# A change to a kernel

A Trainium2 kernel in raw Bass. Each change is traced through the code before it is run; then its result is given, and at the end why.

## The inputs

From the reference program:

~~~python
D_MODEL = 2048
BATCH = 1
SEQ = 256
DEPTH = 2
MEM_LEN = 256
EPS = 1e-6
GDN_HEADS = 8
GDN_DK = 128
GDN_DV = 128
GDN_CONV = 4
GDN_CHUNK = 64
LRU_WIDTH = D_MODEL // 2
LRU_BLOCKS = 8
LRU_BLOCK = LRU_WIDTH // LRU_BLOCKS
LRU_CONV = 4
LRU_C = 8.0
SWA_HEADS = 32
SWA_KV_HEADS = 8
SWA_GROUP = SWA_HEADS // SWA_KV_HEADS
SWA_HD = 64
SWA_WINDOW = 128
SWA_BLOCK = 128
ROPE_THETA = 10000.0
X_HEADS = 4
X_HD = 128
D_FF = 5632
FFN_CONV = 3
GDN_QK = GDN_HEADS * GDN_DK
GDN_V = GDN_HEADS * GDN_DV
GDN_QKV = 2 * GDN_QK + GDN_V
HYB_SIZES = (GDN_QKV, GDN_V, GDN_HEADS, GDN_HEADS, LRU_WIDTH, LRU_WIDTH)
HYB_IN = GDN_QKV + GDN_V + 2 * GDN_HEADS + 2 * LRU_WIDTH
HYB_MIX = GDN_V + LRU_WIDTH
SWA_Q = SWA_HEADS * SWA_HD
SWA_KV = SWA_KV_HEADS * SWA_HD
SWA_SIZES = (SWA_Q, SWA_KV, SWA_KV)
SWA_IN = SWA_Q + 2 * SWA_KV
X_INNER = X_HEADS * X_HD
N_EVEN = (DEPTH + 1) // 2
N_ODD = DEPTH // 2
kernel_name = 'hybrid_gdn_rglru_swa_trunk'
~~~

The reference program's inputs, by name, type and shape:

~~~text
x: float32 [1, 256, 2048]
mem: float32 [1, 256, 2048]
positions: int32 [1, 256]
norm_mix: float32 [2, 2048]
norm_cross: float32 [2, 2048]
norm_mem: float32 [2, 2048]
norm_ffn: float32 [2, 2048]
xq_w: float32 [2, 2048, 512]
xkv_w: float32 [2, 2048, 1024]
xo_w: float32 [2, 512, 2048]
xq_norm: float32 [2, 128]
xk_norm: float32 [2, 128]
ffn_in_w: float32 [2, 2048, 11264]
ffn_conv_w: float32 [2, 3, 5632]
ffn_conv_b: float32 [2, 5632]
ffn_out_w: float32 [2, 5632, 2048]
hyb_in_w: float32 [1, 2048, 6160]
hyb_out_w: float32 [1, 2048, 2048]
gdn_conv_w: float32 [1, 4, 3072]
gdn_a_log: float32 [1, 8]
gdn_dt_bias: float32 [1, 8]
gdn_norm: float32 [1, 128]
lru_conv_w: float32 [1, 4, 1024]
lru_conv_b: float32 [1, 1024]
lru_wr: float32 [1, 8, 128, 128]
lru_br: float32 [1, 1024]
lru_wi: float32 [1, 8, 128, 128]
lru_bi: float32 [1, 1024]
lru_lambda: float32 [1, 1024]
swa_in_w: float32 [1, 2048, 3072]
swa_out_w: float32 [1, 2048, 2048]
swa_q_norm: float32 [1, 64]
swa_k_norm: float32 [1, 64]
swa_sinks: float32 [1, 32]
~~~

## The kernel

This version passes the check below. Parts that the changes do not touch are left out, as marked.

~~~python
import math
from contextlib import ExitStack
import numpy as np
import concourse.bass as bass
from concourse import mybir
F32 = mybir.dt.float32
F32R = mybir.dt.float32r
I32 = mybir.dt.int32
ALU = mybir.AluOpType
ACT = mybir.ActivationFunctionType
AX = mybir.AxisListType
P = 128
TOK = 256
TT = TOK // P
D = 2048
KT = D // P
DEPTH = 2
EPS = 1e-6
HEADS = 8
DK = 128
CHUNK = 64
NCHUNK = TOK // CHUNK
CONV = 4
# ... lines 24 to 29 left out
F_FF = 5632
FT = F_FF // P
# ... lines 32 to 37 left out
PAIRS = HEADS // 2
# ... lines 39 to 44 left out
XQ = [MIXOUT[0] + 32, 0]
# ... lines 46 to 49 left out
SWKV = FFN[0] + FFN_PIECES
# ... lines 51 to 73 left out
    row, col = i[:, None], i[None, :]
    same = row // CHUNK == col // CHUNK
# ... lines 76 to 105 left out
PCOL = {}
for _name, _rows in PARAMS:
    PCOL[_name] = sum(r for _, r in PARAMS[:len(PCOL)])
PARAM_ROWS = sum(r for _, r in PARAMS)
# ... lines 110 to 118 left out
        self.first, self.per, self.loop = self.count, per, i * per
# ... lines 120 to 122 left out
def trunk(nc, a, out):
    ctx = ExitStack()
    with ctx:
        def sb(name, shape, dt=F32, scope=ctx):
            return scope.enter_context(nc.sbuf_tensor(name, shape, dt))
# ... lines 128 to 136 left out
        par = sb("par", [P, PARAM_ROWS])
        rstd = sb("rstd", [P, TOK])
# ... lines 139 to 144 left out
        cols = sb("gdn_cols", [P, 6, 16])
        rowp = sb("gdn_rows", [P, 2, 8])
# ... lines 147 to 151 left out
        ident, ones = c_("ident"), c_("ones")
        wr = kvm[:, 0:1024].rearrange("p (b j) -> p b j", b=8)
        wi = kvm[:, 1024:2048].rearrange("p (b j) -> p b j", b=8)
        eps_col, lnq_col, lnhalf_col, one_col = (ldiv[:, k:k + 1] for k in range(4))
        prow = stage[:].rearrange("p a b -> p (a b)")[:, 0:PARAM_TILES * P].rearrange("p (t c) -> p t c", c=P)
# ... lines 157 to 163 stand in the diff
        with s0:
            x_tok = sb("x_tok", [P, TT, D], scope=s0)
        beta, gg, gc, bexp, kds = (small[:, 16 * k:16 * k + 16] for k in (0, 1, 2, 3, 3))
        s1 = ExitStack()
        with s1:
            pads = sb("conv_pads", [P, 2, 2, TOK + 3], scope=s1)
            qb = sb("q_buf", [P, 512], scope=s1)
            kb = sb("k_buf", [P, 512], scope=s1)
            vbuf = sb("v_buf", [P, 512], scope=s1)
            zs = sb("z_silu", [P, 512], scope=s1)
            W4 = sb("gdn_work", [P, 4, 512], scope=s1)
            kbe = sb("k_beta_exp", [P, 512], scope=s1)
            kdec = sb("k_dec", [P, 512], scope=s1)
            vb = sb("v_beta", [P, 512], scope=s1)
            LT = sb("LT", [P, 512], scope=s1)
            Ufull = sb("U_blocks", [P, 512], scope=s1)
# ... lines 180 to 186 stand in the diff
            xc = sb("lru_x", [P, 512], scope=s1)
            rt = sb("lru_r", [P, 512], scope=s1)
            it = sb("lru_i", [P, 512], scope=s1)
            l2 = sb("lru_l2", [P, 512], scope=s1)
            l1, gl_, osq = vbuf[:], kb[:], usb[:]
            msq = [qb[:], W4[:, 3, :]]
            ba_rows = usb[0:16, 0:TOK]
            x_ss, x_total, x_log, x_err = lp[:, 0, 0:8], lp[:, 1, 0:2], lp[:, 1, 2:4], lp[:, 1, 4:6]
        s2 = ExitStack()
        with s2:
# ... lines 197 to 209 left out
            with s3:
                gpad = sb("ffn_pad", [P, 1, 2, TOK + 2], scope=s3)
                gcv = sb("ffn_conv", [P, 1, 512], scope=s3)
# ... lines 213 to 239 left out
        xk = [m[:, 0:1024].rearrange("p (h m) -> p h m", h=X_HEADS) for m in (kvm, kvm1)]
        xv = [m[:, 1024:2048].rearrange("p (t h d) -> p t h d", t=TT, h=X_HEADS) for m in (kvm, kvm1)]
        SW = ctx.enter_context(nc.psum_tensor("stream", [P, 4, 512], F32))
        BK = ctx.enter_context(nc.psum_tensor("bank", [P, 4, 512], F32))
        ST = [SW[:, i, :] for i in range(2)]
        B = [BK[:, i, :] for i in range(4)] + [SW[:, i, :] for i in (2, 3)]
        def wide(gi):
            s = 2 - 2 * (gi % 2)
            return SW[:, s:s + 2, :]
        def x_bank(g):
# ... lines 250 to 272 left out
        ba_split, ba_done, ba_copied, ba_turned = sem("ba_split"), sem("ba_done"), sem("ba_copied"), sem("ba_turned")
        ln_in, ln_out, g_ready, gc_done, cols_in, cols_out = (sem(n) for n in (
# ... lines 275 to 278 left out
        kt_scaled, vT_done, vb_ready = sem("k_scaled"), sem("v_transposed"), sem("v_beta_ready")
        lx_done, x_masked, tu_done, tu_ready = sem("LX_done"), sem("X_masked"), sem("TU_done"), sem("TU_ready")
        uw_done, u_ready, w_ready = sem("uw_done"), sem("u_ready"), sem("w_ready")
        ws_done, vn_ready, os_done, s_ready = sem("wS_done"), sem("v_new_ready"), sem("oS_done"), sem("state_ready")
        o_sq, o_ss, o_r, gdn_out = sem("o_squared"), sem("o_sumsq"), sem("o_rstd_ready"), sem("gdn_out")
# ... lines 284 to 322 left out
        GROUP = stage_groups()
# ... lines 324 to 447 left out
        def _(act):
            link = Link(act, act_link)
            f = nc.scalar.activation
            def two(ap):
                return ap.rearrange("p (k c) -> p k c", k=2)
# ... lines 453 to 487 left out
            def x_hi(g):
# ... lines 489 to 491 left out
                src = x_bank(g)
# ... lines 493 to 495 left out
                nc.scalar.copy(xT[:, 2 * g:2 * g + 2, :], two(src[:])).then_inc(xt_copied, 1)
# ... lines 497 to 511 left out
            f(rtok[:], x_log, ACT.Exp, scale=-0.5).then_inc(rstd_guess, 1)
            split(5)
            def gates(t):
# ... lines 515 to 521 stand in the diff
                if t == 10:
                    tables(LN_EXP)
                    act.wait_ge(cols_in, 1)
                    f(cols[:, 3, :], cols[:, 2, :], ACT.Exp).then_inc(cols_out, 1)
                    f(cols[:, 4, :], cols[:, 1, :], ACT.Exp).then_inc(cols_out, 1)
            def head_square(ni, g, src, dst):
# ... lines 528 to 530 left out
                f(dst, src, ACT.Square).then_inc(n_sq, 1)
            def head_rstd(ni, bank, dst, width):
# ... lines 533 to 535 left out
                tables(LN_EXP)
                link(f(dst, bank, ACT.Ln, bias=eps_col, scale=1.0 / width))
# ... lines 538 to 549 stand in the diff
                    act.wait_ge(silu_done, 3 * p + 2)
                    if p:
                        act.wait_ge(uw_done, p)
                    f(W4[:, 0, :], qb[:], ACT.Square).then_inc(qk_sq, 1)
                    f(W4[:, 1, :], kb[:], ACT.Square).then_inc(qk_sq, 1)
                if t == 9:
# ... lines 556 to 559 left out
                    f(W4[:, 2, :], W4[:, 2, :], ACT.Exp, scale=-0.5, bias=lnq_col).then_inc(qk_r, 1)
                    f(W4[:, 3, :], W4[:, 3, :], ACT.Exp, scale=-0.5).then_inc(qk_r, 1)
                if t == 11:
                    act.wait_ge(dmin, p + 1)
                    f(W4[:, 3, 0:TOK], W4[:, 3, 0:TOK], ACT.Exp).then_inc(dexp, 1)
                    f(vb[:], B[1][:], ACT.Exp).then_inc(dexp, 1)
                    f(egl[:], B[1][:, CHUNK - 1::CHUNK], ACT.Exp).then_inc(dexp, 1)
# ... lines 567 to 570 left out
                if t in (4 if p else 3, 7, 14):
# ... lines 572 to 574 left out
                    for i in () if p == 0 and j == 0 else (0, 1) if p == 0 and j == 1 else (j,):
                        buf = (qb, kb, vbuf)[i]
                        act.wait_ge(conv_done, 3 * p + i + 1)
                        f(buf[:], buf[:], ACT.Silu).then_inc(silu_done, 1)
# ... lines 579 to 588 stand in the diff
                    f(zs[:], zs[:], ACT.Silu).then_inc(z_ready, 1)
                if t == lru_tick(p):
# ... lines 591 to 600 left out
                if t == lru_tick(p) + 1:
                    act.wait_ge(la_ready, p + 1)
                    f(l2[:], rt[:], ACT.Tanh, scale=-1.0).then_inc(lru_ln, 1)
# ... lines 604 to 606 left out
            def gdn_tail(p, t):
                if t == 0:
# ... lines 609 to 611 left out
                    nc.scalar.copy(wsb[:], B[3][:]).then_inc(w_ready, 1)
# ... lines 613 to 616 left out
                    f(rt[:], rt[:], ACT.Exp).then_inc(lru_ln, 1)
                    f(l1, l2[:], ACT.Ln, bias=one_col).then_inc(lru_ln, 1)
                    f(l2[:], l2[:], ACT.Ln, scale=2.0, bias=ldiv[:, 4:5]).then_inc(lru_ln, 1)
                if t == 1:
                    act.wait_ge(lru_dif, p + 1)
                    f(l2[:], l2[:], ACT.Exp, scale=0.5, bias=lnhalf_col).then_inc(lru_root, 1)
                if t == 7:
                    act.wait_ge(os_done, 4 * p + 4)
                    f(osq, B[5][:], ACT.Square).then_inc(o_sq, 1)
                if t == 8:
                    act.wait_ge(o_ss, p + 1)
                    tables(LN_EXP)
                    link(f(ro[:], B[4][:], ACT.Ln, bias=eps_col, scale=1.0 / DK))
                    f(ro[:], ro[:], ACT.Exp, scale=-0.5).then_inc(o_r, 1)
            def mem_quarter(layer, j):
                if layer == 0:
                    act.wait_ge(pieces_done, MEM[0] - 4 + j + 1)
                    act.wait_ge(mT_done, j + 1)
                    for g in (2 * j, 2 * j + 1):
                        for b in range(2):
                            k = 2 * g + b
                            last = nc.scalar.activation(h[:, k, 0, :], mem_bank(0, g)[:, b * TOK:b * TOK + TOK], ACT.Copy,
                                                        scale=pcol("norm_mem", k))
# ... lines 640 to 643 left out
                else:
                    act.wait_ge(pieces_done, XQ[0] + 4 + j + 1)
                    act.wait_ge(mT_done, 4 + j + 1)
                    for g in (2 * j, 2 * j + 1):
                        for b in range(2):
                            k = 2 * g + b
                            last = nc.scalar.activation(h[:, k, 0, :], mem_bank(1, g)[:, b * TOK:b * TOK + TOK], ACT.Copy,
                                                        scale=pcol("norm_mem", KT + k))
                        last.then_inc(h_hi, 1)
            def mem_side(layer, t):
# ... lines 654 to 659 left out
                if t in (12, 16):
                    act.wait_ge(xvT, 2 * layer + g - 2)
                    nc.scalar.copy(xv[layer][:, :, 2 * (g - 3):2 * (g - 3) + 2, :],
                                   B[1][:].rearrange("p (t h d) -> p t h d", t=TT, h=2)).then_inc(xv_ready, 1)
# ... lines 664 to 683 left out
            def cross(layer):
                def exps(h):
                    act.wait_ge(xneg, 4 * layer + h + 1)
                    for u in range(2):
                        last = f(xp[:, h % 2, u * TOK:u * TOK + TOK], x_scores(layer, h)[:, u * TOK:u * TOK + TOK], ACT.Exp,
                                 scale=xrq[:, 2 * h + u:2 * h + u + 1], bias=xmx[:, h, 2 + u:3 + u], accum_out=xmx[:, h, 4 + u:5 + u])
# ... lines 690 to 695 left out
                def scale(j):
# ... lines 697 to 871 left out
        def _(dve):
            link = Link(dve, dve_link)
            v = nc.vector
            def split(n, i=0):
# ... lines 876 to 879 left out
                v.tensor_tensor(wlo[:, k], raw[:, n % NRAW], whi[:, k].bitcast(F32), ALU.subtract).then_inc(lo_split, 1)
            def two(ap):
                return ap.rearrange("p (k c) -> p k c", k=2)
            def evac_scaled(dst, start, gi, n, i=0, rows=rstd):
                dve.wait_ge(pieces_done, n + 1 + 8 * i)
                r = rows[:].unsqueeze(1).to_broadcast([P, 2, TOK])
                bank = B[4] if gi in (GROUP[XQ[0]], GROUP[SWKV]) else ST[gi % 2]
                v.tensor_tensor(dst, two(bank[:]), r, ALU.mult).then_inc(group_evac, 1)
# ... lines 888 to 891 left out
            def refine_rows(phase):
                dve.wait_ge(rstd_guess, phase + 1)
                mem = phase == S_PHASE["mem0"]
                refine((rstd_m if mem else rstd)[:], rtmp[:], B[5 if mem else 0][:, 0:TOK], D).then_inc(rstd_ready, 1)
                dve.wait_ge(rstd_ready, phase + 1)
            def split_act(dst, src, done):
                link(v.tensor_copy(act_[:, dst, 0, :], src))
                v.tensor_tensor(act_[:, dst, 1, :], src, act_[:, dst, 0, :].bitcast(F32), ALU.subtract).then_inc(done, 1)
            def split_h(g, src, gain, k):
# ... lines 901 to 904 left out
                for b in range(2):
                    s = src[:, b * TOK:b * TOK + TOK]
# ... lines 907 to 916 stand in the diff
                                               par[:, col(taps - 1, b)], par[:, bias(b)], ALU.mult, ALU.add)
# ... lines 918 to 925 stand in the diff
            last.then_inc(consts_set, 1)
            def param_tile(i):
# ... lines 928 to 931 left out
                v.tensor_copy(par[:, j * P + skip:j * P + n], B[3 + i % 2][:, skip:n]).then_inc(par_ready, 1)
# ... lines 933 to 941 left out
            for q in range(4):
# ... lines 943 to 945 left out
                if q == 2:
                    dve.wait_ge(ba_loaded, 16)
                    link(v.tensor_copy(wbah[:], wba[:]))
                    v.tensor_tensor(wbal[:], wba[:], wbah[:].bitcast(F32), ALU.subtract).then_inc(ba_split, 1)
# ... lines 950 to 953 left out
            v.tensor_reduce(x_total, x_ss.rearrange("p (t q) -> p t q", t=TT), AX.X, ALU.add).then_inc(rtok_sum, 1)
# ... lines 955 to 957 left out
            for t in range(TT):
                last = v.tensor_scalar(rtmp[:, t * P:t * P + P], ident, rtok[:, t:t + 1], None, ALU.mult)
            last.then_inc(diag_ready, 1)
# ... lines 961 to 976 stand in the diff
                if t == 6:
                    dve.wait_ge(ln_out, 3)
                    link(v.tensor_scalar(lp[:, 3, :], lp[:, 1, :], 2.0, None, ALU.add))
# ... lines 980 to 982 left out
                if t == 7:
                    link(v.tensor_scalar(lp[:, 5, :], lp[:, 4, :], 1.0 / 17, None, ALU.mult))
                    for m in (15, 13, 11, 9, 7, 5, 3):
                        link(v.scalar_tensor_tensor(lp[:, 5, :], lp[:, 5, :], 1.0 / m, lp[:, 4, :], ALU.add, ALU.mult))
# ... lines 987 to 996 stand in the diff
                    dve.wait_ge(gc_done, 1)
                    link(v.tensor_copy(gc, B[4][:, 256:272]))
                    link(v.tensor_copy(cols[:, 1, :], gc))
                    v.tensor_tensor(cols[:, 2, :], B[4][:, 272:288], gc, ALU.subtract).then_inc(cols_in, 1)
                if t == 11:
                    dve.wait_ge(cols_out, 2)
                    link(v.tensor_tensor(bexp, cols[:, 4, :], beta, ALU.mult))
                    link(v.tensor_scalar(lruc[:, 2, :], lp[:, 4, 16:24], -4.0, None, ALU.mult))
                    link(v.tensor_scalar(lruc[:, 0, :], par[:, PCOL["lru_br"]:PCOL["lru_br"] + 8], 0.5, None, ALU.mult))
                    link(v.tensor_scalar(lruc[:, 1, :], par[:, PCOL["lru_bi"]:PCOL["lru_bi"] + 8], 0.5, None, ALU.mult))
# ... lines 1007 to 1013 stand in the diff
                    link(last)
            def state_update(p, t):
                c = t // 2
                dve.wait_ge(os_done, 4 * p + c + 1)
# ... lines 1018 to 1024 stand in the diff
                n = HYB + PAIR_TICKS * p + t
                j, gi = t // 4, 6 * p + t // 4
                r4 = lambda ap: ap.rearrange("p (u i) -> p u i", u=4)
                mask = lambda name: c_(name, CHUNK).unsqueeze(1).to_broadcast([P, 4, CHUNK])
                X, T, U = (W4[:, k, 0:TOK] for k in range(3))
# ... lines 1030 to 1049 stand in the diff
                    v.tensor_tensor(qb[:], qb[:], W4[:, 2, :], ALU.mult)
                    last = v.tensor_tensor(kb[:], kb[:], W4[:, 3, :], ALU.mult)
                    last.then_inc(qk_n, 1)
                if t == 12:
# ... lines 1054 to 1058 left out
                    v.tensor_tensor(qd[:], qb[:], vb[:], ALU.mult).then_inc(lt_ready, 1)
                if t == 13:
# ... lines 1061 to 1064 left out
                    v.tensor_tensor(r4(U), mask("ident64"), r4(U), ALU.subtract).then_inc(tu_ready, 1)
                if t in (3, 7, 13):
                    if t == 13:
                        j, gi, n = 2, gi - 1, n - 2
                    if p:
                        if j < 2:
                            dve.wait_ge(lt_ready, p)
                        else:
                            dve.wait_ge(vT_done, p)
# ... lines 1074 to 1088 left out
                if t >= 15 and t % 2:
                    dve.wait_ge(tu_done, 5 * p + level)
                    dve.wait_ge(tu_ready, 6 * p + level)
                    if level < 5:
                        v.tensor_tensor(W4[:, 1:3, 0:TOK], W4[:, 1:3, 0:TOK], two(B[3][:]), ALU.subtract).then_inc(tu_ready, 1)
                    else:
                        for c in range(2):
                            rows, o = slice(CHUNK * c, CHUNK * c + CHUNK), CHUNK * c
# ... lines 1097 to 1099 left out
                if t == 15:
                    if p:
                        dve.wait_ge(gdn_out, p)
                    evac_scaled(two(zs[:]), HYB, gi, n)
                if t == 19:
# ... lines 1105 to 1111 stand in the diff
                    for b in range(2):
                        s = slice(b * TOK, b * TOK + TOK)
# ... lines 1114 to 1117 left out
            def hyb_tail(p, t):
                if t == 0:
                    dve.wait_ge(uw_done, p + 1)
                    v.tensor_copy(usb[:], B[2][:]).then_inc(u_ready, 1)
                    dve.wait_ge(u_ready, p + 1)
                if t == 1:
                    dve.wait_ge(os_done, 4 * p + 1)
# ... lines 1125 to 1139 stand in the diff
                    mem_quarter(0, 3)
                    refine_rows(S_PHASE["mem0"])
                if t == 0:
                    dve.wait_ge(lru_ln, 4 * p + 4)
                    v.tensor_tensor(l2[:], l2[:], l1, ALU.subtract).then_inc(lru_dif, 1)
# ... lines 1145 to 1153 left out
                if t == (3 if p == PAIRS - 1 else 4):
                    dve.wait_ge(gate_out, p + 1)
                    link(v.tensor_tensor(xc[:], xc[:], gl_, ALU.mult))
                    split_act(slice(8 + 2 * p, 10 + 2 * p), two(xc[:]), lru_out)
                if t == 8:
                    dve.wait_ge(o_r, p + 1)
                    dve.wait_ge(z_ready, p + 1)
                    link(v.tensor_tensor(ro[:], B[5][:], ro[:], ALU.mult))
                    link(v.scalar_tensor_tensor(ro[:], ro[:], pcol("gdn_norm", 0), zs[:], ALU.mult, ALU.mult))
                    split_act(slice(2 * p, 2 * p + 2), two(ro[:]), gdn_out)
            def mem_quarter(layer, j):
                if layer == 0:
                    dve.wait_ge(pieces_done, MEM[0] - 4 + j + 1)
# ... lines 1167 to 1175 left out
            for p in range(PAIRS):
                for t in range(PAIR_TICKS):
# ... lines 1178 to 1180 left out
                        gates(t)
                    if p or t > 2:
# ... lines 1183 to 1192 stand in the diff
                        hyb_front(p, t)
                    if p:
# ... lines 1195 to 1214 left out
            def head_norm(ni, src, r, s, bank, dst, gain):
                dve.wait_ge(n_r, ni + 1)
                link(refine(r[:], s[:], bank[:], X_HD))
                v.scalar_tensor_tensor(dst, two(src[:]), gain, two(r[:]), ALU.mult, ALU.mult).then_inc(n_out, 1)
# ... lines 1219 to 1230 left out
            def cross(layer):
# ... lines 1232 to 1243 left out
                def scale(j):
# ... lines 1245 to 1251 left out
            def ffn(layer):
# ... lines 1253 to 1255 left out
                for c, size, tile, n, g0 in ffn_parts(layer):
                    cw = PCOL["ffn_conv_w"] + 3 * FT * layer + tile
                    cb = PCOL["ffn_conv_b"] + FT * layer + tile
                    done = (tile // 2) + layer * (FT // 2)
                    with dve.Fori(0, size // 2) as i:
                        link.start(i, 6)
                        for t in range(8):
                            split(n + t + AHEAD, i)
                            if t in (3, 7):
                                dve.wait_ge(ffn_right, 2 * done + t // 4 + 1 + 2 * i)
                                both = wide(g0 + t // 4)
                                v.tensor_tensor(two(frt[:, t // 4]), both[:, :, 0:TOK], two(frt[:, t // 4]), ALU.add).then_inc(group_evac, 1)
                                dve.wait_ge(group_evac, g0 + t // 4 + 1 + 2 * i)
# ... lines 1269 to 1275 stand in the diff
                                link(v.tensor_tensor(two(gcv[:, 0]), two(gcv[:, 0]),
                                                     rstd[:].unsqueeze(1).to_broadcast([P, 2, TOK]), ALU.mult))
# ... lines 1278 to 1284 left out
                    for g in range(8):
# ... lines 1286 to 1291 left out
                        v.tensor_tensor(x2, both[:, :, 0:TOK], x2, ALU.add).then_inc(group_evac, 1)
# ... lines 1293 to 1316 left out
            def common(layer):
# ... lines 1318 to 1333 left out
                negmax, norm, outp, scale = cross(layer)
# ... lines 1335 to 1494 left out
        def _(pe):
            mm = nc.tensor.matmul
            def two(ap):
                return ap.rearrange("p (k c) -> p k c", k=2)
            def transpose(o, i):
                return nc.tensor.transpose(o, i, ident)
# ... lines 1501 to 1519 left out
            def wide_piece(n, gi, q, kts, i, src=h, last_q=3):
# ... lines 1521 to 1524 left out
                bank = wide(gi)
# ... lines 1526 to 1534 left out
            def tick(start, t, src, quarters=4, ready=None, between=None):
# ... lines 1536 to 1538 left out
                bank = B[4] if start in (XQ[0], SWKV) and g == 0 else None
# ... lines 1540 to 1584 left out
            def gates(t):
                if t < 2:
                    x_turn(t + 2)
                if t == 3:
# ... lines 1589 to 1598 left out
                    pe.wait_ge(diag_ready, 1)
                    mm(B[0][:, 0:TOK], ones, rtmp[:], start=True, stop=True).then_inc(ss_done, 1)
# ... lines 1601 to 1608 stand in the diff
                    pe.wait_ge(c_loaded, 16)
                    mm(B[4][:, 256:272], c_("tri"), gg, start=True, stop=True)
                    mm(B[4][:, 272:288], c_("chunk"), gg, start=True, stop=True).then_inc(gc_done, 1)
# ... lines 1612 to 1616 left out
            def chunks(bank, o, lhs, rhs):
                for u in range(4):
                    for c in range(2):
                        rows, s = slice(CHUNK * c, CHUNK * c + CHUNK), slice(u * CHUNK, u * CHUNK + CHUNK)
# ... lines 1621 to 1630 stand in the diff
                    for c in range(2):
                        rows, s = slice(CHUNK * c, CHUNK * c + CHUNK), slice(u * CHUNK, u * CHUNK + CHUNK)
                        last = mm(bank[rows, s], src[rows, s], ident[rows, rows], start=True, stop=True)
                return last
            def hyb_front(p, t):
                X, T, U = (W4[:, k, 0:TOK] for k in range(3))
                if t == 9:
                    pe.wait_ge(qk_sq, 2 * p + 2)
                    mm(B[0][:], ones, W4[:, 0, :], start=True, stop=True)
                    mm(B[1][:], ones, W4[:, 1, :], start=True, stop=True).then_inc(qk_ss, 1)
                if t == 11:
                    pe.wait_ge(qk_n, p + 1)
                    if p == 0:
# ... lines 1644 to 1651 stand in the diff
                            for c in range(2):
                                rows = slice(CHUNK * c, CHUNK * c + CHUNK)
# ... lines 1654 to 1656 left out
                if t == 13:
                    pe.wait_ge(lt_ready, p + 1)
                    chunk_turns(B[2], LT).then_inc(lx_done, 1)
                level = (t - 12) // 2
                if t >= 14 and t % 2 == 0:
                    pe.wait_ge(tu_ready, 6 * p + level)
                    chunks(B[2], 0, LT, T).then_inc(lx_done, 1)
# ... lines 1664 to 1666 left out
                        chunks(B[3], 0, U, X)
                    chunks(B[3], TOK, X, U).then_inc(tu_done, 1)
# ... lines 1669 to 1677 stand in the diff
                    pe.wait_ge(vb_ready, p + 1)
                    for w_, bank in ((wr, B[0]), (wi, B[1])):
# ... lines 1680 to 1683 left out
            def hyb_tail(p, t):
                if t == 0:
# ... lines 1686 to 1688 left out
                    for u in range(4):
                        s = slice(u * P, u * P + P)
                        mm(B[2][:, s], Ufull[:, s], vb[:, s], start=True, stop=True)
                        last = mm(B[3][:, s], kbe[:, s], Ufull[:, s], start=True, stop=True)
# ... lines 1693 to 1726 stand in the diff
                    mm(B[4][:], ones, osq, start=True, stop=True).then_inc(o_ss, 1)
            def mem_sums(j):
                for g in (2 * j, 2 * j + 1):
                    sum_squares("mem0", g, msq, B[5])
            def mem_quarter(layer, j):
                if layer and j % 2:
# ... lines 1733 to 1739 left out
                elif layer == 0:
                    pe.wait_ge(ri_tanh, PAIRS)
                    pe.wait_ge(gdn_out, PAIRS - 1)
# ... lines 1743 to 2101 left out
~~~

## The check

Each version is built for the chip and then run in the instruction-level simulator with its race detector on. The run must end, and the outputs must be finite and agree with the reference within bounds. A version can fail by a data race, a semaphore race, a deadlock, NaN or inf, wrong values, a read of memory that it has not written, or a refusal by the build. The simulator fills memory that was never written with NaN and refuses most reads of bytes that still belong to an earlier tile.

## Change 1, to the kernel above

~~~diff
--- before.py
+++ after.py
@@ -157,7 +157,6 @@
         wba = stage[:].rearrange("p a b -> p (a b)")[:, PARAM_TILES * P:PARAM_TILES * P + KT * 16].rearrange("p (k c) -> p k c", c=16)
         wbah = sb("ba_hi", [P, KT, 16], F32R)
         wbal = sb("ba_lo", [P, KT, 16], F32R)
-        ba = sb("ba", [P, TT, 16])
         lp = sb("log1p", [P, 6, 24])
         rtok = sb("rstd_tok", [P, TT])
         s0 = ExitStack()
@@ -180,7 +179,7 @@
             qd = sb("q_dec", [P, 512], scope=s1)
             usb = sb("u", [P, 512], scope=s1)
             wsb = sb("wT", [P, 512], scope=s1)
-            vnew = sb("v_new", [P, 256], scope=s1)
+            vnew = sb("v_new", [P, P], scope=s1)
             St = sb("state", [P, 256], scope=s1)
             egl = sb("exp_gl", [P, 8], scope=s1)
             ro = sb("o_rstd", [P, 512], scope=s1)
@@ -515,7 +514,10 @@
                 if t == 5:
                     act.wait_ge(b_loaded, 64)
                     tables(LN_EXP)
-                    f(cols[:, 5, 0:8], rowp[:, 0, :], ACT.Exp).then_inc(ln_out, 1)
+                    for hh in range(2):
+                        rows = slice(CHUNK * hh, CHUNK * hh + CHUNK)
+                        last = f(cols[rows, 5, 0:PAIRS], rowp[rows, 0, hh:8:2], ACT.Exp)
+                    last.then_inc(ln_out, 1)
                     act.wait_ge(ln_in, 1)
                     f(lp[:, 1, :], lp[:, 0, :], ACT.Exp).then_inc(ln_out, 1)
                     f(cols[:, 4, :], cols[:, 0, :], ACT.Exp, scale=-1.0).then_inc(ln_out, 1)
@@ -538,12 +540,10 @@
                 f(dst, dst, ACT.Exp, scale=-0.5).then_inc(n_r, 1)
             def scale_keys(p):
                 act.wait_ge(gram_done, p + 1)
-                for u in range(4):
-                    h, tt = 2 * p + u // 2, u % TT
-                    s = slice(u * P, u * P + P)
-                    nc.scalar.activation(kbe[:, s], B[0][:, s], ACT.Copy, scale=bexp[:, tt * 8 + h:tt * 8 + h + 1])
-                    last = nc.scalar.activation(kdec[:, s], B[0][:, s], ACT.Copy,
-                                                scale=cols[:, 3, tt * 8 + h:tt * 8 + h + 1])
+                for c in range(NCHUNK):
+                    s, k = slice(c * P, c * P + P), PAIRS * c + p
+                    nc.scalar.activation(kbe[:, s], B[0][:, s], ACT.Copy, scale=bexp[:, k:k + 1])
+                    last = nc.scalar.activation(kdec[:, s], B[0][:, s], ACT.Copy, scale=cols[:, 3, k:k + 1])
                 last.then_inc(kt_scaled, 1)
             def gdn_front(p, t):
                 if t == 8:
@@ -579,10 +579,9 @@
                 if t == 17:
                     act.wait_ge(vT_done, p + 1)
                     act.wait_ge(lt_ready, p + 1)
-                    for u in range(4):
-                        h, tt = 2 * p + u // 2, u % TT
-                        s = slice(u * P, u * P + P)
-                        last = nc.scalar.activation(vb[:, s], B[1][:, s], ACT.Copy, scale=beta[:, tt * 8 + h:tt * 8 + h + 1])
+                    for c in range(NCHUNK):
+                        s, k = slice(c * P, c * P + P), PAIRS * c + p
+                        last = nc.scalar.activation(vb[:, s], B[1][:, s], ACT.Copy, scale=beta[:, k:k + 1])
                     last.then_inc(vb_ready, 1)
                 if t == 15:
                     act.wait_ge(group_evac, 6 * p + 4)
@@ -907,10 +906,14 @@
                     last = v.scalar_tensor_tensor(h[:, 2 * g + b, 1, :], s, pcol(gain, k + 2 * g + b),
                                                   h[:, 2 * g + b, 0, :].bitcast(F32), ALU.mult, ALU.subtract)
                 last.then_inc(h_ready, 1)
-            def conv(pad, dst, name, col, stride, taps, bias=None, halves=(0, 1)):
+            def chunk_cols(ap, b):
+                return ap[:].rearrange("p (c h j) -> p c h j", c=NCHUNK, h=2)[:, :, b, :]
+            def per_chunk(ap):
+                return ap.rearrange("p (c j) -> p c j", c=NCHUNK)
+            def conv(pad, dst, col, taps, bias=None, halves=(0, 1), by_chunks=False):
                 for b in halves:
-                    if bias is None:
-                        last = v.tensor_scalar(dst[:, b * TOK:b * TOK + TOK], pad[:, b, taps - 1:taps - 1 + TOK],
+                    if by_chunks:
+                        last = v.tensor_scalar(chunk_cols(dst, b), per_chunk(pad[:, b, taps - 1:taps - 1 + TOK]),
                                                par[:, col(taps - 1, b)], None, ALU.mult)
                     else:
                         last = v.tensor_scalar(dst[:, b * TOK:b * TOK + TOK], pad[:, b, taps - 1:taps - 1 + TOK],
@@ -918,8 +921,10 @@
                 for j in range(taps - 1):
                     link(last)
                     for b in halves:
-                        d = dst[:, b * TOK:b * TOK + TOK]
-                        last = v.scalar_tensor_tensor(d, pad[:, b, j:j + TOK], par[:, col(j, b)], d, ALU.mult, ALU.add)
+                        d, tap = dst[:, b * TOK:b * TOK + TOK], pad[:, b, j:j + TOK]
+                        if by_chunks:
+                            d, tap = chunk_cols(dst, b), per_chunk(tap)
+                        last = v.scalar_tensor_tensor(d, tap, par[:, col(j, b)], d, ALU.mult, ALU.add)
                 return last
             for k, value in enumerate((EPS, math.log(DK ** -0.5), math.log(0.5), 1.0, 1e-18)):
                 last = v.memset(ldiv[:, k:k + 1], value)
@@ -961,16 +966,18 @@
             split(5)
             link(v.memset(pads[:, :, :, 0:CONV - 1], 0.0))
             link(v.memset(Ufull[:], 0.0))
-            c3 = lambda ap: ap.rearrange("p (t h) -> p t h", t=TT)
+            by_chunk = lambda ap: ap.rearrange("p (c q) -> p c q", c=NCHUNK)
             def gates(t):
                 if t == 5:
                     dve.wait_ge(b_loaded, 64)
                     dve.wait_ge(ba_turned, 1)
-                    for t in range(TT):
-                        last = v.tensor_scalar(ba[:, t, :], B[3][:, t * 16:t * 16 + 16], rtok[:, t:t + 1], None, ALU.mult)
+                    ba = by_chunk(B[3][:, 0:2 * PAIRS * NCHUNK])
+                    link(v.tensor_scalar(by_chunk(cols[:, 0, :]), ba[:, :, 0:PAIRS], -80.0, None, ALU.max))
+                    for hh in range(2):
+                        rows = slice(CHUNK * hh, CHUNK * hh + CHUNK)
+                        last = v.tensor_tensor(by_chunk(lp[rows, 2, 0:16]), ba[rows, :, PAIRS:2 * PAIRS],
+                                               rowp[rows, 1, hh:8:2].unsqueeze(1).to_broadcast([CHUNK, NCHUNK, PAIRS]), ALU.add)
                     link(last)
-                    link(v.tensor_scalar(c3(cols[:, 0, :]), ba[:, :, 0:8], -80.0, None, ALU.max))
-                    link(v.tensor_tensor(c3(lp[:, 2, 0:16]), ba[:, :, 8:16], rowp[:, 1, :].unsqueeze(1).to_broadcast([P, TT, 8]), ALU.add))
                     link(v.tensor_scalar(lp[:, 2, 16:24], par[:, PCOL["lru_lambda"]:PCOL["lru_lambda"] + 8], -1.0, None, ALU.mult))
                     link(v.tensor_scalar(lp[:, 3, :], lp[:, 2, :], -1.0, None, ALU.mult))
                     v.tensor_tensor(lp[:, 0, :], lp[:, 2, :], lp[:, 3, :], ALU.min).then_inc(ln_in, 1)
@@ -987,10 +994,9 @@
                     link(v.scalar_tensor_tensor(lp[:, 5, :], lp[:, 5, :], 1.0, lp[:, 3, :], ALU.add, ALU.mult))
                     link(v.tensor_scalar(lp[:, 3, :], lp[:, 2, :], 0.0, None, ALU.max))
                     link(v.scalar_tensor_tensor(lp[:, 4, :], lp[:, 5, :], 2.0, lp[:, 3, :], ALU.mult, ALU.add))
-                    for t in range(TT):
-                        last = v.scalar_tensor_tensor(gg[:, t * 8:t * 8 + 8], lp[:, 4, t * 8:t * 8 + 8], -1.0, cols[:, 5, 0:8],
-                                                      ALU.mult, ALU.mult)
-                    last.then_inc(g_ready, 1)
+                    v.scalar_tensor_tensor(by_chunk(gg), by_chunk(lp[:, 4, 0:16]), -1.0,
+                                           cols[:, 5, 0:PAIRS].unsqueeze(1).to_broadcast([P, NCHUNK, PAIRS]),
+                                           ALU.mult, ALU.mult).then_inc(g_ready, 1)
                     link(v.tensor_scalar(cols[:, 0, :], cols[:, 4, :], 1.0, None, ALU.add))
                     link(v.reciprocal(beta, cols[:, 0, :]))
                 if t == 10:
@@ -1007,7 +1013,7 @@
             def qkv_conv(p, j, halves):
                 tile = 8 * j + 2 * p
                 col = lambda k, b: slice(PCOL["gdn_conv_w"] + 24 * k + tile + b, PCOL["gdn_conv_w"] + 24 * k + tile + b + 1)
-                last = conv(pads[:, j % 2], (qb, kb, vbuf)[j], None, col, 0, CONV, halves=halves)
+                last = conv(pads[:, j % 2], (qb, kb, vbuf)[j], col, CONV, halves=halves, by_chunks=True)
                 if halves[-1]:
                     last.then_inc(conv_done, 1)
                 else:
@@ -1018,7 +1024,7 @@
                 dve.wait_ge(s_ready, 3 * p + c)
                 for h in range(2):
                     s = slice(h * P, h * P + P)
-                    last = v.scalar_tensor_tensor(St[:, s], St[:, s], egl[:, 4 * h + c:4 * h + c + 1], B[4][:, s],
+                    last = v.scalar_tensor_tensor(St[:, s], St[:, s], egl[:, 2 * c + h:2 * c + h + 1], B[4][:, s],
                                                   ALU.mult, ALU.add)
                 last.then_inc(s_ready, 1)
             def hyb_front(p, t):
@@ -1030,20 +1036,18 @@
                 if t == 11:
                     dve.wait_ge(gram_done, p + 1)
                     dve.wait_ge(qk_n, p + 1)
-                    for u in range(4):
-                        h, tt = 2 * p + u // 2, u % TT
-                        s = slice(u * CHUNK, u * CHUNK + CHUNK)
-                        last = v.tensor_scalar(W4[:, 3, s], B[4][:, TOK + u * CHUNK:TOK + u * CHUNK + CHUNK],
-                                               gc[:, tt * 8 + h:tt * 8 + h + 1], 0.0, ALU.subtract, ALU.min)
+                    for c in range(NCHUNK):
+                        s, k = slice(c * CHUNK, c * CHUNK + CHUNK), PAIRS * c + p
+                        last = v.tensor_scalar(W4[:, 3, s], B[4][:, TOK + c * CHUNK:TOK + c * CHUNK + CHUNK],
+                                               gc[:, k:k + 1], 0.0, ALU.subtract, ALU.min)
                     last.then_inc(dmin, 1)
                 if t == 10:
                     if p:
                         dve.wait_ge(os_done, 4 * p)
                         dve.wait_ge(uw_done, p)
-                    for hh in range(2):
-                        for buf, src, w in ((kbe, gg, P), (kdec, beta, CHUNK)):
-                            s = c3(src)[:, :, 2 * p + hh:2 * p + hh + 1].to_broadcast([P, TT, w])
-                            v.tensor_copy(buf[:, hh * TOK:hh * TOK + TOK].rearrange("p (t m) -> p t m", t=TT)[:, :, 0:w], s)
+                    for buf, src, w in ((kbe, gg, P), (kdec, beta, CHUNK)):
+                        of_pair = by_chunk(src)[:, :, p:p + 1].to_broadcast([P, NCHUNK, w])
+                        v.tensor_copy(by_chunk(buf[:])[:, :, 0:w], of_pair)
                     if p == 0:
                         gates(10)
                     dve.wait_ge(qk_r, 2 * p + 2)
@@ -1105,7 +1109,7 @@
                     pad = pads[:, gi % 2]
                     dve.wait_ge(group_evac, gi + 1)
                     cb, bb = PCOL["lru_conv_w"] + 2 * p, PCOL["lru_conv_b"] + 2 * p
-                    conv(pad, xc, None, lambda k, b: slice(cb + 8 * k + b, cb + 8 * k + b + 1), 0, CONV,
+                    conv(pad, xc, lambda k, b: slice(cb + 8 * k + b, cb + 8 * k + b + 1), CONV,
                          bias=lambda b: slice(bb + b, bb + b + 1)).then_inc(xc_ready, 1)
                 if t == lru_tick(p) + 1:
                     dve.wait_ge(ri_tanh, p + 1)
@@ -1125,15 +1129,12 @@
                     v.tensor_copy(St[:], B[4][:, 0:256]).then_inc(s_ready, 1)
                 if t in (0, 2, 4, 6):
                     c = t // 2
-                    rows = slice(64 * (c % 2), 64 * (c % 2) + 64)
-                    hs = lambda ap, w: ap.rearrange("p (h x) -> p h x", h=2)[rows, :, w]
-                    u3 = hs(usb[:], slice(c // 2 * P, c // 2 * P + P))
-                    vn = vnew[rows, :].rearrange("p (h x) -> p h x", h=2)
+                    u_c = usb[:, c * P:c * P + P]
                     if c == 0:
-                        v.tensor_copy(vn, u3).then_inc(vn_ready, 1)
+                        v.tensor_copy(vnew[:], u_c).then_inc(vn_ready, 1)
                     else:
                         dve.wait_ge(ws_done, 3 * p + c)
-                        v.tensor_tensor(vn, u3, B[2][rows, 0:256].rearrange("p (h x) -> p h x", h=2), ALU.subtract).then_inc(vn_ready, 1)
+                        v.tensor_tensor(vnew[:], u_c, B[2][:, 0:P], ALU.subtract).then_inc(vn_ready, 1)
                 if t == 5 or (t == 3 and p == PAIRS - 1):
                     state_update(p, t)
                 if t == 0 and p == PAIRS - 1:
@@ -1183,10 +1184,10 @@
                         split(HYB + PAIR_TICKS * p + t + AHEAD)
                     if p == 0 and t == 3:
                         dve.wait_ge(ba_done, 1)
-                        v.tensor_copy(ba_rows, B[5][0:16, 0:TOK]).then_inc(ba_copied, 1)
                         dve.wait_ge(ss_done, 1)
                         v.tensor_copy(rstd[:], B[0][:, 0:TOK]).then_inc(rstd_ready, 1)
                         dve.wait_ge(rstd_ready, 1)
+                        v.tensor_tensor(ba_rows, B[5][0:16, 0:TOK], rstd[0:16, :], ALU.mult).then_inc(ba_copied, 1)
                     if p == 0 and t == 11:
                         gates(t)
                     if t not in (10, 14):
@@ -1269,7 +1270,7 @@
                             if t == 3:
                                 link(v.tensor_tensor(gpad[:, 0, :, 2:2 + TOK], two(frt[:, 0]),
                                                      rstd[:].unsqueeze(1).to_broadcast([P, 2, TOK]), ALU.mult))
-                                conv(gpad[:, 0], gcv[:, 0], None, lambda k, b: bass.ds(cw + FT * k + b + 2 * i, 1), 0, 3,
+                                conv(gpad[:, 0], gcv[:, 0], lambda k, b: bass.ds(cw + FT * k + b + 2 * i, 1), 3,
                                      bias=lambda b: bass.ds(cb + b + 2 * i, 1)).then_inc(gt_conv, 1)
                             if t == 6:
                                 dve.wait_ge(gt_silu, done + 1 + i)
@@ -1601,8 +1602,10 @@
                 if t == 4:
                     pe.wait_ge(ba_copied, 1)
                     pe.wait_ge(par_ready, PARAM_TILES + 1)
-                    for k in range(TT):
-                        last = nc.tensor.transpose(B[3][:, k * 16:k * 16 + 16], ba_rows[:, k * P:k * P + P], ident[0:16, 0:16])
+                    for c in range(NCHUNK):
+                        for hh in range(2):
+                            last = mm(B[3][CHUNK * hh:CHUNK * hh + CHUNK, c * 8:c * 8 + 8], ba_rows[:, c * CHUNK:c * CHUNK + CHUNK],
+                                      ident[0:16, hh:16:2], start=True, stop=True)
                     last.then_inc(ba_turned, 1)
                 if t == 9:
                     pe.wait_ge(g_ready, 1)
@@ -1621,10 +1624,14 @@
                         last = mm(bank[rows, o + u * CHUNK:o + u * CHUNK + CHUNK], lhs[rows, s], rhs[rows, s], start=True, stop=True)
                 return last
             def chunk_grams(bank, o, lhs, rhs):
-                for u in range(4):
-                    for c in range(2):
-                        rows, s = slice(CHUNK * c, CHUNK * c + CHUNK), slice(u * P + CHUNK * c, u * P + CHUNK * c + CHUNK)
-                        last = mm(bank[rows, o + u * CHUNK:o + u * CHUNK + CHUNK], lhs[:, s], rhs[:, s], start=True, stop=True)
+                for c in range(NCHUNK):
+                    for hh in range(2):
+                        rows, s = slice(CHUNK * hh, CHUNK * hh + CHUNK), slice(c * P + CHUNK * hh, c * P + CHUNK * hh + CHUNK)
+                        last = mm(bank[rows, o + c * CHUNK:o + c * CHUNK + CHUNK], lhs[:, s], rhs[:, s], start=True, stop=True)
+                return last
+            def head_turns(bank, src):
+                for c in range(NCHUNK):
+                    last = transpose(bank[:, c * P:c * P + P], src[:, c * P:c * P + P])
                 return last
             def chunk_turns(bank, src):
                 for u in range(4):
@@ -1644,8 +1651,7 @@
                         pe.wait_ge(cols_in, 1)
                     chunk_grams(B[2], 0, kb, kb)
                     chunk_grams(B[2], TOK, kb, qb)
-                    for u in range(4):
-                        transpose(B[0][:, u * P:u * P + P], kb[:, u * P:u * P + P])
+                    head_turns(B[0], kb)
                     units(B[1], kbe, c_("tri"))
                     for o, rows_of, cols_of in ((0, kdec, ident), (TOK, kbe, c_("tri"))):
                         for u in range(4):
@@ -1669,9 +1675,7 @@
                 if t == 17:
                     pe.wait_ge(silu_done, 3 * p + 3)
                     pe.wait_ge(dexp, 3 * p + 3)
-                    for u in range(4):
-                        last = transpose(B[1][:, u * P:u * P + P], vbuf[:, u * P:u * P + P])
-                    last.then_inc(vT_done, 1)
+                    head_turns(B[1], vbuf).then_inc(vT_done, 1)
                 if t == lru_tick(p):
                     pe.wait_ge(xc_ready, p + 1)
                     pe.wait_ge(kt_scaled, p + 1)
@@ -1693,34 +1697,37 @@
                     last.then_inc(uw_done, 1)
                 c = t // 2
                 if t in (2, 4, 6):
-                    rows = slice(64 * (c % 2), 64 * (c % 2) + 64)
                     pe.wait_ge(s_ready, 3 * p + c)
                     if c == 1:
                         pe.wait_ge(w_ready, p + 1)
-                    for h in range(2):
-                        i0 = h * TOK + c * CHUNK
-                        last = mm(B[2][rows, h * P:h * P + P], wsb[:, i0:i0 + CHUNK], St[:, h * P:h * P + P],
-                                  start=True, stop=True)
+                    for hh in range(2):
+                        rows, i0 = slice(CHUNK * hh, CHUNK * hh + CHUNK), c * P + hh * CHUNK
+                        last = mm(B[2][rows, 0:P], wsb[:, i0:i0 + CHUNK], St[:, hh * P:hh * P + P], start=True, stop=True)
                     last.then_inc(ws_done, 1)
                 if t in (1, 3, 5, 7):
-                    tt, half = c // 2, c % 2
-                    rows = slice(64 * half, 64 * half + 64)
                     pe.wait_ge(vn_ready, 4 * p + c + 1)
                     if c == 0 and p:
                         pe.wait_ge(gdn_out, p)
                     if c == 0 and p == PAIRS - 1:
                         pe.wait_ge(rstd_ready, S_PHASE["mem0"] + 1)
-                    for h in range(2):
-                        i0 = h * TOK + c * CHUNK
-                        o = B[5][:, i0:i0 + CHUNK]
-                        if c:
-                            mm(o, St[:, h * P:h * P + P], qd[:, i0:i0 + CHUNK], start=False, stop=False, skip_group_check=True)
-                        u0, a0 = (2 * h + tt) * P, TOK + (2 * h + tt) * CHUNK
-                        last = mm(o, vnew[rows, h * P:h * P + P], LT[rows, a0:a0 + CHUNK],
-                                  start=(c == 0 and h == 0), stop=(c == 3), skip_group_check=True)
-                        if c < 3:
-                            last = mm(B[4][:, h * P:h * P + P], kdec[rows, u0:u0 + P], vnew[rows, h * P:h * P + P],
-                                      start=True, stop=True)
+                    def out_cols(hh):
+                        return slice(hh * TOK + c * CHUNK, hh * TOK + c * CHUNK + CHUNK)
+                    def half(hh):
+                        return slice(CHUNK * hh, CHUNK * hh + CHUNK)
+                    def decayed(hh):
+                        return mm(B[5][:, out_cols(hh)], vnew[half(hh), :], LT[half(hh), TOK + c * CHUNK:TOK + c * CHUNK + CHUNK],
+                                  start=(c == 0 and hh == 0), stop=(c == 3), skip_group_check=True)
+                    def outer(hh):
+                        return mm(B[4][:, hh * P:hh * P + P], kdec[half(hh), c * P:c * P + P], vnew[half(hh), :], start=True, stop=True)
+                    if c:
+                        for hh in range(2):
+                            mm(B[5][:, out_cols(hh)], St[:, hh * P:hh * P + P], qd[:, c * P + hh * CHUNK:c * P + hh * CHUNK + CHUNK],
+                               start=False, stop=False, skip_group_check=True)
+                    last = decayed(0)
+                    if c < 3:
+                        outer(1)
+                        outer(0)
+                    last = decayed(1)
                     last.then_inc(os_done, 1)
                 if t == 8:
                     pe.wait_ge(o_sq, p + 1)
~~~

### Trace

1. Hunks in order.
- `ba` tile removed.
- `vnew` shrinks from 256 to 128 columns.
- ACT gates: `cols[:,5]` is filled by halves from `rowp`.
- `scale_keys` and the `vb` scaling are indexed by chunk, `k = PAIRS*c+p`.
- `conv` gains `by_chunks` and loses two parameters.
- DVE gates read `B[3]` as [P,4,8].
- `gg` is one instruction.
- `qkv_conv` writes chunk layout.
- `egl` index becomes `2*c+h`.
- `dmin` and the `kbe`/`kdec` broadcasts go by chunk.
- LRU and FFN `conv` calls are edited.
- `vn` uses all 128 rows.
- `ba_rows` is multiplied by `rstd` and moves after `rstd_ready`.
- PE turns `ba_rows` with eight matmuls.
- Grams and transposes go by chunk.
- The wS, oS and state matmuls use row halves per head.

2. The new layout. Old block u was (head, token tile), with the token as partition. New block c is a chunk, with partition 64*hh+j. `chunk_cols(dst,b)` writes columns c*128+b*64+j from `per_chunk(pad[:, b, 3:259])`, four runs of 64. For c=0,b=0 that is 0..63; for c=1,b=1 it is 192..255; for c=3,b=1 it is 448..511. Both halves together cover all 512 columns before `conv_done`. Later taps use the same view. The printed callers without `by_chunks` (LRU, FFN) pass a bias, so the removed `bias is None` branch is not needed there.

3. Gates matmul. `ba_rows[0:16, c*64:+64]` is stationary (K=16, M=64) and `ident[0:16, hh:16:2]` moving (N=8). Column q picks row hh+2q: q=0..3 are beta heads hh, hh+2, hh+4, hh+6, and q=4..7 are rows 8+hh+2(q-4). Output rows 64*hh, columns 8c..8c+7; the last is 24..31. Eight matmuls fill 128 rows by 32 columns, and `B[3][:, 0:2 * PAIRS * NCHUNK]` is exactly 32. Each starts and stops, so a cleared bit elsewhere loses no data.

4. Is the gate scaling still right, and who wrote `rstd`? The code order is wait `ss_done`, copy `B[0]` to `rstd` with `rstd_ready`, wait `rstd_ready` 1, then the multiply. `B[0]` is ones times diag(rtok), so each row holds rtok by token, and `rstd[0:16,:]` scales every token properly. The multiply has one PSUM and one SBUF input. Written before read.

5. Could moving `ba_copied` after `ss_done` hang? PE waits `ba_copied` under `if t == 4`. The matmul that gives `ss_done` stands above that, after `if t == 3` and some omitted lines, and the wait printed before it is on `diag_ready`, which DVE raises before the pair loop. With it in tick 3, PE reaches it first and no cycle forms. The omitted lines do not show a different tick.

6. Gate arithmetic. `cols[:,0]` column 4c+q takes `ba[:,:,0:4]`. `lp[rows,2,0:16]` adds `rowp[rows,1,hh:8:2]`, broadcast [64,4,4], which is head 2q+hh. `cols[rows,5,0:4]` is the same selection of row 0. Both ACT instructions precede the single `ln_out` increment on a strict FIFO engine, so the count stays 3. The `gg` product uses `cols[:,5,0:PAIRS]`, all 128 rows written. `tri` and `chunk` act within 64-row blocks, so `gc` is the cumulative sum per head and chunk. The loop variable `t` is no longer shadowed inside `gates`; t=5 and t=7 match no later printed branch.

7. Pair broadcasts. For p=2, `by_chunk(gg)[:,:,2:3]` broadcasts to [P,4,128] in `kbe`, and beta fills the first 64 of each 128 in `kdec`. `units(B[1], kbe, tri)` then gives column 128c+64hh+j = gc of that row, the layout of `qb`. `egl` reads columns 63, 127, ..., index 2c+hh, which agrees with `egl[:, 2c+h]`. `dmin` subtracts `gc[:,k]`, k=4c+p: c=3,p=3 gives 15, the last column. The lines inside `units` and the small-matmul body are left out, but their block and half structure is the same.

8. Grams, turns and solve. `chunk_grams` takes columns c*128+64hh into rows 64hh, column 64c. `head_turns` puts (hh,j) on partitions, so per-partition `bexp`, `cols[:,3]` and `beta` at k are right. `B[2]` of the uw step is u with rows (hh,j), and `wsb` column c*128+64hh+j agrees with `i0 = c * P + hh * CHUNK`.

9. Is `vnew` overwritten early? It now has one buffer for all four chunks. At t=2 DVE waits `ws_done` 3p+1. PE issues that matmul after tick 1's `decayed`/`outer`, which read `vnew`; the Trainium skill's TensorE page says matmuls finish in program order, so those reads are over. At t=4 and t=6 the same holds with 3p+2 and 3p+3. For the next pair, t=0 waits `uw_done` p+1, from a PE instruction after the previous tick 7. Closed by `dve.wait_ge(ws_done, 3 * p + c)` and `dve.wait_ge(uw_done, p + 1)`.

10. Output accumulation. c=0: `decayed(0)` starts and clears the bank, `decayed(1)` finds clear bits and overwrites columns 256..319. c=1: both `St` matmuls have start False on fresh columns 64.. and 320.., so they overwrite; `decayed` then adds. c=3 has no `outer`. `out_cols` keeps head-major order, so `osq`, `zs` and `ro` still agree. `os_done` sits on the last matmul, after both `outer`s.

11. Do two row tiles hit one bank? `decayed(0)` uses rows 0..63, `outer(1)` rows 64..127, `outer(0)` rows 0..63, `decayed(1)` rows 64..127, with banks B[5], B[4], B[4], B[5]. `outer(1)`/`outer(0)` are adjacent, different row tiles, same bank and all four quadrants; at c=3 so are the two `decayed`. The Trainium skill's PSUM page warns that TensorE writes from different row tiles into one bank at the same time collide. The previous code kept one half per chunk. `chunks` also changes halves, but there the output quadrants differ. This is a genuine hardware hazard. Within one engine's queue the matmuls start and complete in order, and the result in that order is correct; whether the simulator's detector reports same-engine row-tile overlap is not shown.

12. Legality: half slices start at 0 or 64, both operands of each half matmul share the start, and no DVE instruction takes two PSUM inputs. SBUF use only falls.

13. Weighing: layouts, indices, counts and waits all agree. The riskiest new access is the single-buffered `vnew`, closed by `ws_done`; the remaining doubt is the row-tile overlap in B[4] and B[5], possible rather than certain. The forecast is a pass, with a bank conflict as the second choice.

Verdict before the run: it passes the check (chance of passing: 70 in 100).

### Result

The version failed with a data race.

~~~text
PsumBankConflict: PSUM bank conflict (core 0): PE WRITE(stream) and the earlier PE WRITE(stream) both use PSUM bank 2, partitions 0-31, and nothing orders them: the earlier instruction is PE instruction #902 and engine PE is only synchronized with PE instructions through #876. PSUM collision: two Tensor Engine matmuls from different row tiles (stationary operands at SBUF partitions 64 and 0, tiling mode 64x128) write the same PSUM bank quadrant (partitions 0-127 and 0-127) without ordering. The PE array runs different row tiles of one tiling mode concurrently; on trn2 this is NRT error 1004 (PSUM_COLLISION) at 4 or more fp32 columns per matmul and silently wrong sums at 1-2 columns.
Prior Instruction I-9050 :  PE Matmult out=[dt.float32@stream_set+1152:[[2048, 128], [1, 128]]] in=[dt.float32@v_new_set+8192:[[128, 64], [1, 128]], dt.float32@k_dec_set+32768:[[512, 64], [1, 128]]] start_tensor_calc=True stop_tensor_calc=True tile_size=(64, 128) tile_position=(64, 0) 
Current Instruction I-9051 :  PE Matmult out=[dt.float32@stream_set+1024:[[2048, 128], [1, 128]]] in=[dt.float32@v_new_set:[[128, 64], [1, 128]], dt.float32@k_dec_set:[[512, 64], [1, 128]]] start_tensor_calc=True stop_tensor_calc=True tile_size=(64, 128) tile_position=(0, 0) 
~~~

## Trying a fix

Step 11 found it: instructions I-9050 and I-9051 are `outer(1)` and `outer(0)`, row tiles 64 and 0, both writing B[4], stream bank 2. The two `decayed` calls share B[5] likewise. A PE wait must separate the row tiles in every tick, c=3 included.

~~~diff
--- before.py
+++ after.py
@@ -281,4 +281,5 @@
         ws_done, vn_ready, os_done, s_ready = sem("wS_done"), sem("v_new_ready"), sem("oS_done"), sem("state_ready")
         o_sq, o_ss, o_r, gdn_out = sem("o_squared"), sem("o_sumsq"), sem("o_rstd_ready"), sem("gdn_out")
+        row_tile_done = sem("row_tile_done")
         z_ready = sem("z_ready")
         xc_ready, ri_done, ri_tanh, la_ready = sem("lru_x_ready"), sem("lru_ri_done"), sem("lru_ri_tanh"), sem("lru_la_ready")
@@ -1726,5 +1727,8 @@
                     last = decayed(0)
                     if c < 3:
-                        outer(1)
+                        last = outer(1)
+                    last.then_inc(row_tile_done, 1)
+                    pe.wait_ge(row_tile_done, 4 * p + c + 1)
+                    if c < 3:
                         outer(0)
                     last = decayed(1)
~~~

The wait covers `outer(1)` and, by matmul completion order, `decayed(0)`, before either second write to B[4] or B[5]. One increment per tick gives 4p+c+1, and the last is 16. The matmul that increments waits on nothing later, so no deadlock arises. Across ticks, `vn_ready` orders PE behind the wS matmuls. The new risks are one more semaphore against the unprinted total and a fault elsewhere that this one hid; both look small. Chance of passing: 87 in 100.

The patched version passed the check.

The run confirms that one PE wait per odd tick closes the B[4] conflict; it was not run on a chip. It cures the fault: every second write to `B[4]` or `B[5]` now stands behind the wait. The `decayed` half of the patch was not tested alone. "A PE wait must separate the row tiles" is too strong: giving each head its own bank would also satisfy the rule, if banks were free; left-out lines decide that.

## Why change 1 failed

The rule is on the Trainium skill's PSUM page: TensorE writes from different row tiles of one tiling mode may not be in one bank × quadrant at once, and software has to order them.

Before the change both heads of a chunk used the same `rows`, so one row tile. The half changed only with the next chunk, after PE had waited `vn_ready`.

A chip would be harmed: at 128 columns the rule predicts error 1004 (not run on one).

The trace in hindsight. Step 11 had the very pair, and quoted the warning, then let it go: "Within one engine's queue the matmuls start and complete in order, and the result in that order is correct". In-order start and completion does not exclude overlap: a later matmul can start on its own row tile while the earlier one is still writing. The printed operands (64 rows from partition 0 or 64, both outputs in `B[4]`) and the absence of a wait between `outer(1)` and `outer(0)` settled it. Step 13 then called it "possible rather than certain" and forecast a pass, although the two calls stand in chunks 0 to 2 of every pair. Its claim that the waits all agree is false for the same reason, and its riskiest access was not `vnew`.

Step 11's second suspicion is real too: the two `decayed` calls write `B[5]` from rows 0 and 64. The message does not name them, but the same rule covers them, and in the patched version the wait stands between them as well. Steps 9 and 10, on the reuse of `vnew` and on the accumulation flags, hold.

To carry over. When a relayout moves contraction operands into different partition halves, check which row tile feeds each PSUM bank × quadrant; TensorE queue order does not order writes from different row tiles of one tiling mode into one bank × quadrant.
